# A change to a kernel

A Trainium2 kernel in raw Bass. Each change is traced through the code before it is run; then its result is given, and at the end why.

## The inputs

From the reference program:

~~~python
D_MODEL = 1024
BATCH = 1
SEQ = 256
DEPTH = 1
HEAD_DIM = 64
DSA_GROUPS = ((128, 1), (512, 4), (2048, 16))
DSA_HEADS_PER_GROUP = 4
DSA_HEADS = DSA_HEADS_PER_GROUP * len(DSA_GROUPS)
MOBA_HEADS = 8
MOBA_BLOCK = 256
MOBA_TOPK = 3
MOBA_Q_CHUNK = 64
D_FF = ((8 * D_MODEL // 3 + 127) // 128) * 128
DSA_WIDTH = DSA_HEADS * HEAD_DIM
MOBA_WIDTH = MOBA_HEADS * HEAD_DIM
DSA_OUT = DSA_HEADS_PER_GROUP * HEAD_DIM
IN_WIDTH = 3 * DSA_WIDTH + 3 * MOBA_WIDTH + 2 * D_MODEL
EPS = 1e-6
NEG = -1e30
f32 = jnp.float32
DEPTH_2 = 2
N_Q_A = 16
N_KV_A = 2
GROUP_A = N_Q_A // N_KV_A
WINDOW = 128
BLOCK = 128
N_H_B = 16
ROT_DIM = HEAD_DIM // 4
ROPE_THETA = 500000.0
D_FF_2 = -(-8 * D_MODEL // (3 * 256)) * 256
N_MIXERS = 2
N_A = (DEPTH_2 + 1) // 2
N_B = DEPTH_2 // 2
QKV_A = (N_Q_A + 2 * N_KV_A) * HEAD_DIM
QKV_B = 3 * N_H_B * HEAD_DIM
_drawn_inputs = setup_inputs
def setup_inputs(seed=0):
    out = dict(first_inputs(seed))
    for name, value in second_inputs(seed + 1).items():
        if name != "x":
            out[name + "_2"] = value
    return out
def setup_inputs(seed=0):
    import zlib
    import numpy as np
    out = dict(_drawn_inputs(seed))
    spreads = {}
    factors = {'norm_ffn1': 5.695,
     'norm_mix': 6.612,
     'norm_ffn2': 7.26,
     'norm_final': 2.768,
     'ada_b_2': 3.764,
     'norm1_g_2': 4.204,
     'q_norm_a_2': 8.0,
     'k_norm_a_2': 8.0,
     'sinks_a_2': 32.297,
     'norm2_g_2': 6.08}
    for name, (base, spread) in spreads.items():
        noise = np.random.default_rng([zlib.crc32(name.encode()), seed]).standard_normal(out[name].shape)
        drawn = base * np.exp(spread * noise) if base else spread * noise
        out[name] = __import__('jax').numpy.asarray(drawn.astype(out[name].dtype))
    for name, factor in factors.items():
        out[name] = (out[name] * factor).astype(out[name].dtype)
    return out
~~~

## The kernel

This version passes the check below. Parts that the changes do not touch are left out, as marked.

~~~python
import itertools
from contextlib import ExitStack
import numpy as np
import concourse.bass as bass
from concourse import mybir
ACT = mybir.ActivationFunctionType
ALU = mybir.AluOpType
AX = mybir.AxisListType
F32 = mybir.dt.float32
F32R = mybir.dt.float32r
I32 = mybir.dt.int32
P = 128
D = 1024
S = 256
KT = D // P
FF = 2816
NJ = FF // P
HD = 64
BIG = 1e30
EPS = 1e-6
THETA = 500000.0
GROUP = 2
NRAW = 4
NW = 8
# ... lines 25 to 30 stand in the diff
TWO_PI = (6.283203125, -1.7814338207244873e-05, -3.4822063010864213e-09)
MOD_9 = (3.0615234375, 0.0004667043685913086, -2.3415095640189065e-08)
MOD_20 = (0.3367919921875, 3.403425216674805e-05, 1.0915450765480728e-09)
def ffn_units(i):
    g, u, d = (x + str(i) for x in "gud")
    out = [("tm", "gu" + str(i), k) for k in range(KT)]
    for j in range(4, NJ):
        out += [("fm", g, j), ("fm", u, j)] + ([("tm", d, j - KT)] if j >= KT else [])
    return out + [("tm", d, j) for j in range(NJ - KT, NJ)]
def ada_units(lo, hi):
    return [("ada", v, k) for v in range(lo, hi) for k in range(KT)]
def spread(units, ada, start=13, end=8):
# ... lines 43 to 82 left out
NEXT_NORM = {0: 1, 1: 3, 2: 5}
# ... lines 84 to 89 left out
class Signal:
    def __init__(self, sem, step=1):
        self.sem, self.step, self.n, self.at, self.counted = sem, step, 0, {}, False
    def tick(self, *events):
        self.n += self.step
        for event in events:
            event = event if isinstance(event, tuple) else (event,)
            assert self.at.get(event, self.n) == self.n, event
            self.at[event] = self.n
        self.at[()] = self.n
        return self.sem, self.step
    def of(self, *event):
        return self.sem, self.at[event] if self.counted else self.at.get(event, 1)
# ... lines 103 to 107 left out
    def wait_ge(self, sem, value):
        if self.seen.get(id(sem), 0) < value:
            self.seen[id(sem)] = value
            self.e.wait_ge(sem, value)
# ... lines 112 to 114 left out
def program(nc: bass.Bass, io, out):
    ctx = ExitStack()
    sb = lambda name, shape, dt=F32: ctx.enter_context(nc.sbuf_tensor(name, shape, dt))
# ... lines 118 to 124 left out
    XH, XL = X2[:, :, 0, :], X2[:, :, 1, :]
    HH, HL = sb("hh", [P, KT, S], F32R), sb("hl", [P, KT, S], F32R)
    WH, WL = sb("wh", [P, NW, D], F32R), sb("wl", [P, NW, D], F32R)
# ... lines 128 to 134 left out
    ARENA = 7160
    arena = sb("arena", [P, ARENA + 5896])
    PS = ctx.enter_context(nc.psum_tensor("ps", [P, 8 * 512], F32))
    AR = lambda off, n: arena[:, off:off + n]
    VEC = [AR(ARENA + D * i, D) for i in range(5)]
    bank = lambda b, n=512, off=0: PS[:, 512 * b + off:512 * b + off + n]
    halves = lambda x: [x[:, 0:512], x[:, 512:1024]]
    RES, XN = [halves(res[t]) for t in range(2)], [halves(xn[t]) for t in range(2)]
    GAIN = [halves(gain_sb[:, i, :]) for i in range(2)]
# ... lines 144 to 168 left out
    FINAL = [halves(AR(2048, D)), halves(AR(0, D))]
# ... lines 170 to 207 left out
    junk = {q: halves(a) for q, a in JUNK.items()}
    junk[2] = halves(MPT)
# ... lines 210 to 222 left out
    N = {u: n for n, u in enumerate(weights)}
# ... lines 224 to 232 left out
    def final_rows(q, t):
        return FINAL[t] if q == 3 else XN[t]
    vectors = nc.dram_tensor("vectors", (len(VECTORS), D), F32, kind="Internal").ap()
    raw_in = [signal(f"raw{i}", 16) for i in range(NRAW)]
    first_in = [signal(f"first{i}", 16) for i in range(FIRST)]
# ... lines 238 to 240 left out
    c_in, angle_in, turn_in, window_in = (signal(s, 16) for s in ("c", "angle", "turn", "window"))
# ... lines 242 to 245 left out
    formed = signal("formed")
    w_hi, w_lo = signal("w_hi"), signal("w_lo")
# ... lines 248 to 250 left out
    vec = signal("vec")
# ... lines 252 to 254 left out
        g, at = i // GROUP, i % GROUP
# ... lines 256 to 259 left out
    def vector_there(v):
        return vector_in[v % 5].of(v)
    def vector_free(v):
        if v < 7:
            return formed.of("p tiles", "w", 15)
        return vec.of({7: "gated", 8: "gained", 9: "out", 10: "gated", 11: "gained"}[v], 4 if v < 10 else 5, 1, 1)
    def mm(e, o, a, b, start, stop):
        return e.matmul(o, a, b, start=start, stop=stop)
    def sync(sp):
# ... lines 269 to 281 left out
        def vector_back(v):
# ... lines 283 to 285 left out
            e.dma_start(VEC[v % 5], vectors[v:v + 1, :].partition_broadcast(P)).then_inc(*vector_in[v % 5].tick(v))
        def table(i):
            e.dma_start(TAB[i % 2], io["tables"][i]).then_inc(*tab_in[i % 2].tick(i))
        e.dma_start(RES[0][0], halves(io["x"][0:P, :])[0]).then_inc(*x_in[0].tick())
# ... lines 290 to 293 left out
        for c in range(2):
            e.dma_start(RES[1][c], halves(io["x"][P:2 * P, :])[c]).then_inc(*x_in[2 + c].tick())
# ... lines 296 to 301 left out
        for g in range(NRAW, n_groups):
            for u in units[(g - NRAW) * GROUP:(g - NRAW + 1) * GROUP]:
                if u[0] == "ada":
                    sp.wait_ge(*ada.of(*u[1:]))
                else:
                    sp.wait_ge(*w_lo.of(N[u]))
# ... lines 308 to 334 left out
                e.dma_start(head_gain[:, HD:2 * HD], io["qk_gain"][1:2, :].partition_broadcast(P)).then_inc(*turn_in.tick())
                sp.wait_ge(*pooled.of("pair"))
                for i, c in enumerate((q_scale, k_scale)):
                    for half in range(2):
                        e.dma_start(c[HD * half + 16:HD * half + HD, :], io["qk_col"][i, :, :]).then_inc(*turn_in.tick())
                e.dma_start(neg_sink, io["sinks"].partition_broadcast(P)).then_inc(*turn_in.tick("all"))
            if g in out_after:
                columns_out(out_after[g])
            if g in back_after:
                vector_back(back_after[g])
            if g == window_at + 5:
                sp.wait_ge(*vec.of("out", 3, 1, 1))
# ... lines 347 to 354 stand in the diff
        sp.wait_ge(out_in.sem, out_in.n)
    def tensor(pe):
        e = pe.e
        evicted = {b: [] for b in range(8)}
        taken = [0]
        def claim(b):
            for s in evicted[b]:
                pe.wait_ge(*s)
            evicted[b] = None
        def take(tag):
            n = taken[0]
            assert weights[n] == tag, (weights[n], tag)
            taken[0] += 1
            return n
        def feature_major_parts(tag, q, b):
            n = take(tag)
            claim(b)
            place[tag] = b
            pe.wait_ge(*w_hi.of(n))
            for half in range(2):
# ... lines 375 to 377 left out
                for k in range(4 * half, 4 * half + 4):
                    mm(e, bank(b), WH[:, n % NW, P * k:P * k + P], X2[:, k, :, :], k == 0, False)
            pe.wait_ge(*w_lo.of(n))
            for k in range(KT):
                i = mm(e, bank(b, S), WL[:, n % NW, P * k:P * k + P], XH[:, k, :], False, k == KT - 1)
            i.then_inc(*formed.tick(("used", n), tag))
        def x_side(q):
            event = lambda k, t: ("x", q, t, k // 4) if q else ("first", t, k // 2)
            return lambda k, t: (XH[:, k, P * t:P * t + P], XL[:, k, P * t:P * t + P],
                                 x_hi.of(*event(k, t)), x_lo.of(*event(k, t)))
        def token_major(n, side, k, t, c, first, last, base, *events):
            xh, xl, hi, lo = side(k, t)
            b, cs = base + 2 * t + c, slice(512 * c, 512 * c + 512)
            if first:
                claim(b)
            pe.wait_ge(*hi)
            pe.wait_ge(*w_hi.of(n))
            mm(e, bank(b), xh, WH[:, n % NW, cs], first, False)
            pe.wait_ge(*w_lo.of(n))
            mm(e, bank(b), xh, WL[:, n % NW, cs], False, False)
            pe.wait_ge(*lo)
            i = mm(e, bank(b), xl, WH[:, n % NW, cs], False, last)
            if events:
                i.then_inc(*formed.tick(*events))
        def transposed(src, ready, b, *event):
            claim(b)
            place[event] = b
            pe.wait_ge(*ready)
            for i in range(4):
# ... lines 407 to 413 stand in the diff
            groups += [list(range(n_k - tail, n_k))] if tail else []
            for g, group in enumerate(groups):
                got = {i: take(tags[i]) for i in group}
                at_end = tail and g == len(groups) - 1
                for t in range(2):
                    if prelude and g == 0:
                        prelude(t)
                    order = [(c, i) for c in range(2) for i in group] if at_end else [(c, i) for i in group for c in range(2)]
                    for c, i in order:
                        if at_end and mid and (t, c) == (1, 1):
                            mid(i - group[0])
# ... lines 425 to 437 stand in the diff
                transposed(final_rows(q, t)[half], vec.of("out", q, t, half), b, "x", q, t, half)
                evicted[b] = [x_lo.of("x", q, t, half)]
        def first_move(t, turn):
            for j in range(4):
                b = next(turn)
                claim(b)
                place["first", t, j] = b
                pe.wait_ge(*vec.of("out", 0, t, j // 2))
                for i in range(2):
                    at = P * (2 * (j % 2) + i)
                    z = e.transpose(bank(b, P, P * i), XN[t][j // 2][:, at:at + P], ident[:])
                z.then_inc(*formed.tick(("first", t, j), *([("x", 0, t, j // 2)] if j % 2 else [])))
                evicted[b] = [x_lo.of("first", t, j)]
        def boundary(q, turn):
            def mid(x):
                if x == 2:
                    move(q, 0, turn)
            return mid
# ... lines 456 to 462 stand in the diff
            turn = early = itertools.cycle([0, 1, 2, 3])
            if q == 0:
                first_move(0, turn)
            phase([("tm", "gu" + str(i), k) for k in range(KT)], x_side(q), list(range(KT)), TAIL, 0, "gu" + str(i), turn,
                  lambda t, c: vec.of("rows", i, t) if c else acted.of("wide", i, t), base=4,
                  before_last=lambda: move(q, 1, turn) if q else first_move(1, turn))
            h_side = lambda k, t: (HH[:, k % KT, P * t:P * t + P], HL[:, k % KT, P * t:P * t + P],
                                   x_hi.of("h4", i, t) if k < 4 else x_hi.of("h", i, k),
                                   x_lo.of("h4", i, t) if k < 4 else x_lo.of("h", i, k))
            for j in range(4, NJ):
                if j == KT:
                    turn = high
                b = next(turn)
                feature_major_parts(("fm", g, j), q, b)
                evicted[b] = [vec.of("gate", i, j)]
                if j == 4:
                    for t in range(2):
                        b = next(turn)
                        transposed(xn[t], vec.of("rows", i, t), b, "rows", i, t)
                        evicted[b] = [x_lo.of("h4", i, t)]
                b = next(turn)
                feature_major_parts(("fm", u, j), q, b)
                evicted[b] = [vec.of("up", i, j)]
                if j >= KT:
                    n = take(("tm", d, j - KT))
                    for t in range(2):
                        for c in range(2):
                            events = [("used", n), ("h free", i, j)] if (t, c) == (1, 1) else []
# ... lines 491 to 497 stand in the diff
            def quarter(t):
                b = next(turn)
                claim(b)
                place["quarter", q, t] = b
                for h, n in enumerate(pair):
                    pe.wait_ge(*w_hi.of(n))
                    pe.wait_ge(*w_lo.of(n))
                    for kk in range(4):
                        k, cs = 4 * h + kk, slice(256 * kk, 256 * kk + 256)
                        xh, xl, hi, lo = x_side(q)(k, t)
                        pe.wait_ge(*hi)
                        mm(e, bank(b, 256), xh, WH[:, n % NW, cs], k == 0, False)
                        mm(e, bank(b, 256), xh, WL[:, n % NW, cs], False, False)
                        pe.wait_ge(*lo)
                        i = mm(e, bank(b, 256), xl, WH[:, n % NW, cs], False, k == KT - 1)
                    if h or t:
                        i.then_inc(*formed.tick(*([("quarter", q, t)] if h else []), *([("used", n)] if t else [])))
                evicted[b] = [acted.of("v rest", t)]
            pair += [take(("tq", "v1", i)) for i in range(2)]
            phase([("tm", "v1", k) for k in range(KT)], x_side(q), list(range(KT)), 3, 0, "v1", turn,
                  lambda t, c: vec.of("v1", t) if c else acted.of("v1", t), before_last=lambda: move(q, 1, turn), prelude=quarter)
            def projection(name, m):
                b = next(turn)
# ... lines 521 to 524 left out
            def pair_values(j):
                kind, hp, t = M_PAIRS[j]
                if t == 0:
                    claim(4)
# ... lines 529 to 541 left out
            turn = itertools.cycle([7, 5, 6])
            for k in range(len(M_PAIRS) + 2):
                if k < len(M_PAIRS):
# ... lines 545 to 547 left out
                    for b in banks:
                        claim(b)
                    for g in range(M_GROUPS[kind]):
# ... lines 551 to 554 left out
                        for half in range(2):
                            at, rows = pair_scores(k, half) + w * g, slice(HD * half, HD * half + HD)
# ... lines 557 to 568 left out
                if 0 <= j < len(M_PAIRS):
                    n_v = pair_width(j) // P
                    for c in range(-(-2 * n_v // 4)):
                        b = next(turn)
                        claim(b)
# ... lines 574 to 580 left out
            turn = itertools.cycle([4, 5, 6, 7])
            def upward(name, m):
# ... lines 583 to 587 left out
                b = next(turn)
                claim(b)
                place["up", name, m] = b
                pe.wait_ge(*w_hi.of(n))
                pe.wait_ge(*w_lo.of(n))
                for k in range(kt):
# ... lines 594 to 596 left out
                    mm(e, bank(b, S), WH[:, n % NW, at:at + P], HH[:, t0 + k, :], k == 0, False)
                    mm(e, bank(b, S), WL[:, n % NW, at:at + P], HH[:, t0 + k, :], False, False)
                    z = mm(e, bank(b, S), WH[:, n % NW, at:at + P], HL[:, t0 + k, :], False, k == kt - 1)
                z.then_inc(*formed.tick(("up", name, m), *([("used", n)] if m % per == per - 1 else [])))
# ... lines 601 to 607 left out
            phase([("tm", "w_out", k) for k in range(KT)], merged_side, list(range(KT)), 0, TAIL, "w_out", turn, residual(2),
                  mid=boundary(2, turn))
        def sliding(q):
# ... lines 611 to 613 left out
            def quarter(t):
                b = 4 + t
                claim(b)
                place["quarter", q, t] = b
                for h, n in enumerate(pair):
                    pe.wait_ge(*w_hi.of(n))
                    pe.wait_ge(*w_lo.of(n))
                    for kk in range(4):
                        k, cs = 4 * h + kk, slice(256 * kk, 256 * kk + 256)
                        xh, xl, hi, lo = x_side(q)(k, t)
                        pe.wait_ge(*hi)
                        mm(e, bank(b, 256), xh, WH[:, n % NW, cs], k == 0, False)
                        mm(e, bank(b, 256), xh, WL[:, n % NW, cs], False, False)
                        pe.wait_ge(*lo)
                        i = mm(e, bank(b, 256), xl, WH[:, n % NW, cs], False, k == KT - 1)
                    if h or t:
                        i.then_inc(*formed.tick(*([("quarter", q, t)] if h else []), *([("used", n)] if t else [])))
                evicted[b] = [acted.of("kv", t), vec.of("head", t, 16)]
            def queries(k, t, c):
                n = N["tm", "qkv2", k]
                events = ([("qkv2", t, c)] if k == KT - 1 else []) + ([("used", n)] if (t, c) == (1, 1) else [])
                token_major(n, x_side(q), k, t, c, k == 0, k == KT - 1, 0, *events)
# ... lines 636 to 639 left out
            def outward(k, t, c):
                n = N["tm", "wo_a", k]
                events = ([("wo_a", t, c)] if k == KT - 1 else []) + ([("used", n)] if (t, c) == (1, 1) else [])
                token_major(n, y_side, k, t, c, k == 0, k == KT - 1, 0, *events)
                if k == KT - 1:
                    evicted[2 * t + c] = [residual(4)(t, c)]
            def turn_k():
# ... lines 647 to 651 left out
                z.then_inc(*formed.tick(("turn k",)))
                evicted[b] = [acted.of("k")]
            def turn_q(t, c, b):
# ... lines 655 to 659 left out
                z.then_inc(*formed.tick(("turn q", t, c)))
# ... lines 661 to 754 left out
        def stick(q):
            turn = itertools.cycle([4, 5, 6, 7])
# ... lines 757 to 782 left out
            def subtract_sums(p):
                z = score_bank(p)
                pe.wait_ge(*acted.of("tri"))
                for s, half in ((sh, x_hi), (sl, x_lo)):
                    pe.wait_ge(*half.of("sp", p))
                    for h in range(2):
                        e.matmul(bank(z + h, 384), tri[:], s[:, 384 * h:384 * h + 384], start=False, stop=True, skip_group_check=True)
                        x = e.matmul(bank(z + h, P, P), neg_ones[:], s[:, 384 * h + 256:384 * h + 384], start=False, stop=True,
                                     skip_group_check=True)
# ... lines 792 to 807 left out
            turn = itertools.cycle([5, 6, 7])
# ... lines 809 to 827 left out
            def last_outward(k, t, c):
                n = N["tm", "wo_b", k]
                events = ([("wo_b", t, c)] if k == KT - 1 else []) + ([("used", n)] if (t, c) == (1, 1) else [])
# ... lines 831 to 857 left out
    def vector(dv):
        e = dv.e
        split = [0]
        def low_half(n):
            src = raw(weights[n])[0]
            dv.wait_ge(*w_hi.of(n))
            e.tensor_tensor(WL[:, n % NW, :], src, WH[:, n % NW, :].bitcast(F32), ALU.subtract).then_inc(*w_lo.tick(n))
        def condition(v, k):
# ... lines 866 to 870 left out
            e.tensor_tensor_reduce(out=src, in0=src, in1=cond, scale=1.0, scalar=column_bias[:, at_:at_ + 1], op0=ALU.mult,
                                   op1=ALU.add, accum_out=column[:, at_:at_ + 1]).then_inc(*ada.tick((v, k)))
            if k == KT - 1 and VECTORS[v][1] in (SC1, SC2):
                dv.wait_ge(*ada.of(v, k))
                c, g = column[:, KT * v:KT * v + KT], column_gain[:, KT * (v // 3):KT * (v // 3) + KT]
                e.scalar_tensor_tensor(c, c, 1.0, g, ALU.add, ALU.mult).then_inc(*vec.tick(("column", v)))
# ... lines 877 to 884 left out
        def at(n, limit=None):
            low_to(n + LEAD - 1 if limit is None else limit)
        def x_low(q, t):
            for half in range(2):
                dv.wait_ge(*x_hi.of("x", q, t, half))
                ps = bank(place["x", q, t, half]).rearrange("p (f c) -> p f c", f=4)
                cut = lambda x: x[:, 4 * half:4 * half + 4, P * t:P * t + P]
                e.tensor_tensor(cut(XL), ps, cut(XH).bitcast(F32), ALU.subtract).then_inc(*x_lo.tick(("x", q, t, half)))
        def first_rows(t, c):
            dv.wait_ge(*x_in[2 * t + c].of())
            dv.wait_ge(*pooled.of("power", 0, t))
            e.tensor_scalar(XN[t][c], RES[t][c], rstd[t][:, 0:1], 32.0, ALU.mult, ALU.mult).then_inc(*vec.tick(("out", 0, t, c)))
        def first_low(t, j):
            dv.wait_ge(*first_gain_in.of())
            dv.wait_ge(*x_hi.of("first", t, j))
            for k in range(2 * j, 2 * j + 2):
                cut = lambda x: x[:, k, P * t:P * t + P]
                i = e.scalar_tensor_tensor(cut(XL), bank(place["first", t, j], P, P * (k % 2)), first_gain[:, k:k + 1],
                                           cut(XH).bitcast(F32), ALU.mult, ALU.subtract)
            i.then_inc(*x_lo.tick(("first", t, j), *([("x", 0, t, j // 2)] if j % 2 else [])))
        def residual(q, t, c, name):
            r, b = RES[t][c], bank(2 * t + c)
            dv.wait_ge(*formed.of(name, t, c))
            if q in FACTOR:
                e.scalar_tensor_tensor(r, b, FACTOR[q], r, ALU.mult, ALU.add).then_inc(*vec.tick(("sum", q, t, c)))
                return
            v = GATE[q]
            dv.wait_ge(*vector_there(v))
            if (q, t) == (4, 0):
                dv.wait_ge(*formed.of("values", "w", 12 + c))
            e.tensor_tensor(XN[t][c], b, halves(VEC[v % 5])[c], ALU.mult).then_inc(*vec.tick(("gated", q, t, c)))
            if c:
                if q == 4:
                    dv.wait_ge(*acted.of("res", t, c))
                dv.wait_ge(*vec.of("gated", q, t, c))
                e.tensor_tensor(RES[t][c], RES[t][c], XN[t][c], ALU.add).then_inc(*vec.tick(("sum", q, t, c)))
        def gained(q, t, c):
            r, x = RES[t][c], XN[t][c]
            if q in GAIN_FOR:
# ... lines 924 to 926 left out
                e.scalar_tensor_tensor(x, r, 32.0, GAIN[slot][c], ALU.mult, ALU.mult).then_inc(*vec.tick(("gained", q, t, c)))
            elif q == 3:
                dv.wait_ge(*vec.of("both"))
                dv.wait_ge(*vec.of("sum", q, t, c))
                e.scalar_tensor_tensor(FINAL[t][c], r, 32.0, halves(BOTH)[c], ALU.mult, ALU.mult).then_inc(
                    *vec.tick(("gained", q, t, c)))
            else:
                v = SCALE[q]
                dv.wait_ge(*vector_there(v))
                dv.wait_ge(*(vec if c else pooled).of("sum", q, t, c))
                e.scalar_tensor_tensor(x, r, 32.0, halves(VEC[v % 5])[c], ALU.mult, ALU.mult).then_inc(
                    *vec.tick(("gained", q, t, c)))
        def mean_square(q, t):
            dv.wait_ge(*acted.of("square", q, t, 1))
            e.tensor_scalar(msq[t], ssq[t][:, 0:1], ssq[t][:, 1:2], float(D * EPS), ALU.add, ALU.add).then_inc(
                *vec.tick(("msq", q, t)))
        def product(t, c):
# ... lines 944 to 946 left out
            e.tensor_tensor(XN[t][c], RES[t][c], GAIN[1][c], ALU.mult).then_inc(*vec.tick(("product", t, c)))
        def normalised(q, t, meanwhile=None):
            if meanwhile is not None:
                low_to(meanwhile)
            if q == 3:
                dv.wait_ge(*vec.of("msq", q, t))
                dv.wait_ge(*acted.of("final square", t, 0))
                e.scalar_tensor_tensor(msf[t][:, 0:1], msq[t], float(D * EPS), ssf[t][:, 0:1], ALU.mult, ALU.add).then_inc(
# ... lines 955 to 957 left out
                e.tensor_tensor(msf[t][:, 1:2], msf[t][:, 0:1], ssf[t][:, 1:2], ALU.add).then_inc(*vec.tick(("final msq", t)))
# ... lines 959 to 962 left out
            for c in range(2):
                x = final_rows(q, t)[c]
                dv.wait_ge(*vec.of("gained", q, t, c))
                if q in SHIFT:
                    dv.wait_ge(*vector_there(SHIFT[q]))
# ... lines 968 to 971 left out
        def boundary(q, name, n):
            for c in range(2):
                residual(q, 0, c, name)
                if (q, c) == (3, 1):
                    product(0, c)
                gained(q, 0, c)
            mean_square(q, 0)
            normalised(q, 0)
            residual(q, 1, 0, name)
            x_low(q, 0)
            gained(q, 1, 0)
            residual(q, 1, 1, name)
            gained(q, 1, 1)
            mean_square(q, 1)
            normalised(q, 1, n + 4)
# ... lines 987 to 992 left out
        def ffn(i, q):
# ... lines 994 to 1007 left out
            for t in range(2):
# ... lines 1009 to 1011 left out
                e.tensor_tensor(xn[t][:, 0:512], wide[t], bank(5 + 2 * t), ALU.mult).then_inc(*vec.tick(("rows", i, t)))
            for j in range(4, NJ):
                at(N["fm", g, j])
                if j == 4:
                    for t in range(2):
                        dv.wait_ge(*x_hi.of("h4", i, t))
                        cut = lambda x: x[:, 0:4, P * t:P * t + P]
                        e.tensor_tensor(cut(HL), bank(place["rows", i, t]).rearrange("p (f c) -> p f c", f=4),
                                        cut(HH).bitcast(F32), ALU.subtract).then_inc(*x_lo.tick(("h4", i, t)))
# ... lines 1021 to 1023 left out
                e.tensor_tensor(gate_sum[j % 2], gate_part[j % 2], bank(place["fm", g, j], S), ALU.add).then_inc(
# ... lines 1025 to 1029 left out
                e.tensor_tensor(up_sum[j % 2], up_part[j % 2], bank(place["fm", u, j], S), ALU.add).then_inc(
# ... lines 1031 to 1037 left out
                e.tensor_tensor(prod[j % 2], silu[j % 2], up_sum[j % 2], ALU.mult).then_inc(*vec.tick(("prod", i, j)))
# ... lines 1039 to 1042 left out
                if (i, j) == (1, 20):
                    dv.wait_ge(*acted.of("final gain"))
                    dv.wait_ge(*vector_there(0))
                    e.tensor_tensor(BOTH, gain_sb[:, 1, :], VEC[0], ALU.mult).then_inc(*vec.tick(("both",)))
# ... lines 1047 to 1050 left out
        def angles():
# ... lines 1052 to 1085 left out
            mid = nearest(near, 2.0 ** -9)
# ... lines 1087 to 1101 left out
            e.tensor_scalar(both_angles[:, 16:32], both_angles[:, 0:16], 0.5, None, ALU.mult).then_inc(*vec.tick(("angles",)))
# ... lines 1103 to 1108 left out
        def inverse_of(total, inverse, *event):
            e.reciprocal(inverse, total).then_inc(*vec.tick(event))
            dv.wait_ge(*vec.of(*event))
        def mixer(q):
# ... lines 1113 to 1120 left out
            def combined(name, m):
# ... lines 1122 to 1126 left out
                e.scalar_tensor_tensor(dst, bank(place["fm", name, m], S), factor, dst, ALU.mult, ALU.add).then_inc(
# ... lines 1128 to 1135 left out
            for k in range(len(M_PAIRS) + 2):
                if k < len(M_PAIRS):
# ... lines 1138 to 1140 left out
                    for half in range(2):
# ... lines 1142 to 1144 left out
                        else:
                            i_tab, off = 4 + h // 3, 384 * (h % 3)
# ... lines 1147 to 1183 left out
            for m in range(KT):
                for name in "ab":
# ... lines 1186 to 1192 left out
                    e.tensor_tensor(MTMP[m % 2][name == "b"], bank(place["up", name, m], S), gate_at[2 * m + (name == "b")],
                                    ALU.mult).then_inc(*vec.tick(("up", name, m)))
# ... lines 1195 to 1199 left out
        def sliding(q):
            n = N["tq", "qkv2", 0]
            def scales(t, h0, n, squares):
                cols = slice(18 * t + h0, 18 * t + h0 + n)
                dv.wait_ge(*acted.of("head square", t, h0))
                e.tensor_reduce(ss[:, cols], heads(squares), axis=AX.X, op=ALU.add).then_inc(*vec.tick(("head sum", t, h0)))
                dv.wait_ge(*vec.of("head sum", t, h0))
                e.tensor_scalar(ss[:, cols], ss[:, cols], float(HD * EPS), None, ALU.add).then_inc(*vec.tick(("head ss", t, h0)))
            def turned_heads(t, h0, n, src, with_turn):
                cols = slice(18 * t + h0, 18 * t + h0 + n)
                dst = heads(QK[t][:, HD * h0:HD * (h0 + n)])
                dv.wait_ge(*pooled.of("head power", t, h0))
                e.tensor_tensor(dst, heads(src), rs[:, cols].unsqueeze(2).to_broadcast([P, n, HD]), ALU.mult).then_inc(
# ... lines 1213 to 1224 left out
                e.tensor_tensor(x2, parts[2], parts[3], ALU.add).then_inc(*vec.tick(("turned", t, h0)))
# ... lines 1226 to 1238 left out
            def y_low(g):
                t, x = g // 2, g % 2
                dv.wait_ge(*x_hi.of("yw", t, x))
                cut = lambda z: z[:, 4 * x:4 * x + 4, P * t:P * t + P]
                e.tensor_tensor(cut(HL), spread_out.rearrange("p (f c) -> p f c", f=4), cut(HH).bitcast(F32),
                                ALU.subtract).then_inc(*x_lo.tick(("yw", t, x)))
            def weighted(g):
                dv.wait_ge(*formed.of("values", "w", 4 * g + 3))
                dv.wait_ge(*acted.of("spread", g))
                e.tensor_tensor(spread_out, spread_out, bank(Y_BANK[g]), ALU.mult).then_inc(*vec.tick(("y", "w", g)))
            lows = (1, 2, 3, 8, 10, 11, 12, 13)
            for i in range(19):
# ... lines 1251 to 1266 left out
                if i - 1 in (3, 7, 11, 15):
                    c = slice(8 * (i // 4 - 1), 8 * (i // 4 - 1) + 8)
# ... lines 1269 to 1278 left out
                if i in (5, 9, 13, 17):
                    g = i // 4 - 1
                    c = slice(8 * g, 8 * g + 8)
                    dv.wait_ge(*acted.of("sink", g))
                    dv.wait_ge(*acted.of("p", "w", 4 * g + 3, 1))
                    e.tensor_tensor(total_w[:, c], total_w[:, c], extra_w[:, c], ALU.add).then_inc(*vec.tick(("total", g)))
# ... lines 1285 to 1294 left out
                if i in (4, 8):
                    scales(1, 2 * i - 8, 8, XN[1][i // 4 - 1])
# ... lines 1297 to 1321 left out
        def stick(q):
            n = N["tm", "v3", 0]
            low_to(n + TAIL - 1)
            x_low(q, 1)
            for k in range(TAIL, KT):
# ... lines 1327 to 1330 left out
            def masked(p):
# ... lines 1332 to 1334 left out
                e.tensor_tensor(v, v, unseen.unsqueeze(1).unsqueeze(1).to_broadcast([P, 2, 2, P]), ALU.add).then_inc(
                    *vec.tick(("masked", p)))
            def terms(p, between=None):
# ... lines 1338 to 1341 left out
                e.scalar_tensor_tensor(by_head(ksp[p % 2]), score_pair(p)[:, :, 0:384], 0.0, by_head(kab[p % 2]), ALU.max,
                                       ALU.add).then_inc(*vec.tick(("terms", p)))
# ... lines 1344 to 1347 left out
            def y_low(m):
                lo, hi = ((HL, HH) if m < 5 else (XL, XH))
                dv.wait_ge(*x_hi.of("yk", m))
                e.tensor_tensor(lo[:, m % 5, :], bank(4, 256), hi[:, m % 5, :].bitcast(F32), ALU.subtract).then_inc(
                    *x_lo.tick(("yk", m)))
            def combined(name, m):
                dst = kqk[m % 4][name == "k3"]
                dv.wait_ge(*acted.of(name, m))
                e.scalar_tensor_tensor(dst, bank(place["fm", name, m], S), 0.125 if name == "q3" else 1.0, dst, ALU.mult,
                                       ALU.add).then_inc(*vec.tick((name, m)))
# ... lines 1358 to 1375 left out
            low_to(N["tm", "wo_b", KT - TAIL] + 4)
# ... lines 1377 to 1400 left out
        low_to(2)
        mean_square(0, 1)
        for c in range(2):
            first_rows(1, c)
        low_to(3)
        for j in range(2, 4):
            first_low(0, j)
        ffn(0, 0)
        mixer(1)
        ffn(1, 2)
        sliding(3)
# ... lines 1412 to 1429 stand in the diff
        def high_to(n):
            while done[0] <= min(n, len(weights) - 1):
                m = done[0]
                src, there = raw(weights[m])
                ac.wait_ge(*there)
                if m >= NW:
                    ac.wait_ge(*formed.of("used", m - NW))
                e.activation(WH[:, m % NW, :], src, ACT.Copy).then_inc(*w_hi.tick(m))
                done[0] += 1
        def at(n, limit=None):
            high_to(n + LEAD if limit is None else limit)
# ... lines 1441 to 1446 left out
        def first_high(t, j):
            ac.wait_ge(*first_gain_in.of())
            ac.wait_ge(*formed.of("first", t, j))
            for k in range(2 * j, 2 * j + 2):
                i = e.activation(XH[:, k, P * t:P * t + P], bank(place["first", t, j], P, P * (k % 2)), ACT.Copy,
                                 scale=first_gain[:, k:k + 1])
            i.then_inc(*x_hi.tick(("first", t, j), *([("x", 0, t, j // 2)] if j % 2 else [])))
        def square(q, t, c):
# ... lines 1455 to 1460 left out
            e.activation(junk[q][c], RES[t][c], ACT.Square, accum_out=ssq[t][:, c:c + 1]).then_inc(
                *acted.tick(("square", q, t, c)))
            if q == 3:
                ac.wait_ge(*(vec if (t, c) == (0, 1) else pooled).of("product", t, c))
                ac.wait_ge(*acted.of("square", q, t, c))
                e.activation(junk[q][c], XN[t][c], ACT.Square, accum_out=ssf[t][:, c:c + 1]).then_inc(
                    *acted.tick(("final square", t, c)))
        def boundary(q, n):
            square(q, 0, 0)
            square(q, 0, 1)
            x_high(q, 0)
            square(q, 1, 0)
            high_to(n + 4)
            square(q, 1, 1)
            high_to(n + 5)
        def ending(tags, tail):
            for u in tags[:len(tags) - tail]:
                at(N[u])
            n = N[tags[-1]]
            at(n, n - tail + NW)
            return n
        def ffn(i, q):
            g, u, d = (x + str(i) for x in "gud")
            n = N["tm", "gu" + str(i), 0]
            high_to(n + TAIL - 1)
# ... lines 1486 to 1490 left out
            for k in range(TAIL, KT):
# ... lines 1492 to 1498 left out
            for j in range(4, NJ):
# ... lines 1500 to 1530 left out
            n = ending([("tm", d, j) for j in range(NJ - KT, NJ)], TAIL)
            if i < 3:
                boundary(NEXT_NORM[i], n)
# ... lines 1534 to 1617 left out
        def sliding(q):
            n = N["tq", "qkv2", 0]
            high_to(n + 6)
            def square_q(t, c):
                ac.wait_ge(*formed.of("qkv2", t, c))
                ac.wait_ge(*acted.of("res", t, c))
                e.activation(XN[t][c], bank(2 * t + c), ACT.Square).then_inc(*acted.tick(("head square", t, 8 * c)))
# ... lines 1625 to 1636 left out
            for t in range(2):
                for c in range(2):
                    ac.wait_ge(*pooled.of("power", 3, t))
                    ac.wait_ge(*vec.of("gained", 3, t, c))
                    e.activation(RES[t][c], XN[t][c], ACT.Copy, scale=rstd[t][:, 0:1]).then_inc(*acted.tick(("res", t, c)))
# ... lines 1642 to 1645 left out
            ac.wait_ge(*formed.of("turn k"))
            e.activation(keys, bank(7, S), ACT.Copy, scale=k_scale).then_inc(*acted.tick(("k",)))
            def q_turned(t, c):
                ac.wait_ge(*formed.of("turn q", t, c))
                e.activation(AR(4 * S * c, 4 * S).rearrange("p (f c) -> p f c", f=4)[:, :, P * t:P * t + P],
                             bank(place["turn q", t, c]).rearrange("p (f c) -> p f c", f=4), ACT.Copy, scale=q_scale).then_inc(
# ... lines 1652 to 1701 left out
        def stick(q):
# ... lines 1703 to 1742 left out
            def y_high(m):
                hi = HH if m < 5 else XH
                ac.wait_ge(*formed.of("values", "k", m))
                e.activation(hi[:, m % 5, :], bank(4, 256), ACT.Copy).then_inc(*x_hi.tick(("yk", m)))
# ... lines 1747 to 1768 left out
        e.dma_start(RES[0][1], halves(io["x"][0:P, :])[1]).then_inc(*x_in[1].tick())
# ... lines 1770 to 1788 left out
    def gpsimd(po):
# ... lines 1790 to 1800 left out
        def gated_sum(q, t):
            po.wait_ge(*vec.of("gated", q, t, 0))
            if q == 4:
                po.wait_ge(*acted.of("res", t, 0))
            e.tensor_tensor(RES[t][0], RES[t][0], XN[t][0], ALU.add).then_inc(*pooled.tick(("sum", q, t, 0)))
# ... lines 1806 to 1815 left out
        for m in range(KT):
            po.wait_ge(*vec.of("up", "b", m))
            e.tensor_tensor(MTMP[m % 2][0], MTMP[m % 2][0], MTMP[m % 2][1], ALU.add).then_inc(*pooled.tick(("up sum", m)))
# ... lines 1819 to 1824 left out
        e.tensor_scalar(neg_sink, neg_sink, -1.0, None, ALU.mult).then_inc(*pooled.tick(("sinks",)))
# ... lines 1826 to 1833 left out
        for t in range(2):
            for c in range(1 + t):
# ... lines 1836 to 1838 left out
                e.tensor_tensor(XN[t][c], RES[t][c], GAIN[1][c], ALU.mult).then_inc(*pooled.tick(("product", t, c)))
            power(3, t)
        def head_power(t, h0, n):
            cols = slice(18 * t + h0, 18 * t + h0 + n)
            po.wait_ge(*vec.of("head ss", t, h0))
            e.tensor_tensor(rs[:, cols], ss[:, cols], mhalf[:, 0:n], ALU.pow).then_inc(*pooled.tick(("head power", t, h0)))
        def turned_heads(h0):
# ... lines 1846 to 1855 left out
            e.tensor_tensor(x2, parts[2], parts[3], ALU.add).then_inc(*pooled.tick(("turned", 1, h0)))
# ... lines 1857 to 1985 left out
~~~

## The check

Each version is built for the chip and then run in the instruction-level simulator with its race detector on. The run must end, and the outputs must be finite and agree with the reference within bounds. A version can fail by a data race, a semaphore race, a deadlock, NaN or inf, wrong values, a read of memory that it has not written, or a refusal by the build. The simulator fills memory that was never written with NaN and refuses most reads of bytes that still belong to an earlier tile. The race detector takes semaphore waits and drains, with what follows from them, as order. Queue order serves between TensorE's matmuls and transposes, except in the row-tile case below; on another engine it does not order a compute instruction's write after an earlier compute instruction's read, whatever the distance. It also counts as data races, when nothing orders them, two engines on one PSUM bank and 32-partition quadrant, reads included; two matmuls from different row tiles of one tiling mode into one bank and quadrant; and two Pool instructions in which different Q7 cores both read or both write the same 16 partitions, the cores being counted from each operand's start partition. A wait on an engine's compute instruction covers its earlier compute instructions. Most reads of SBUF or PSUM bytes last written under another tensor's name are refused, padding included.

## Change 1, to the kernel above

~~~diff
--- before.py
+++ after.py
@@ -25,6 +25,7 @@
 LEAD = NW - 2
 FIRST = 2
 TAIL = 5
+LAST = ((0, 384), (384, 128))
 SH1, SC1, G1, SH2, SC2, G2 = range(6)
 VECTORS = [(l, v) for l in range(2) for v in (SC1, SH1, G1, SC2, SH2, G2)]
 GAINS = ("norm_mix", "norm_ffn2", "norm_final")
@@ -347,8 +348,7 @@
                 e.dma_start(mask, io["window"]).then_inc(*window_in.tick())
         for t in range(2):
             for c in range(2):
-                cols = 256 if (t, c) == (1, 1) else 512
-                for at in range(0, 512, cols):
+                for at, cols in (LAST if (t, c) == (1, 1) else ((0, 512),)):
                     sp.wait_ge(*vec.of("store", t, c, at))
                     e.dma_start(halves(out[P * t:P * t + P, :])[c][:, at:at + cols], RES[t][c][:, at:at + cols]).then_inc(
                         *out_in.tick())
@@ -407,7 +407,7 @@
                 x = e.transpose(bank(b, P, P * i), src[:, P * i:P * i + P], ident[:])
             x.then_inc(*formed.tick(event))
         def phase(tags, side, ks, head, tail, name, turn, evictions, first=True, base=0, before_last=None, mid=None,
-                  prelude=None):
+                  prelude=None, split=False):
             n_k = len(ks)
             groups = [list(range(head))] if head else []
             groups += [[i] for i in range(head, n_k - tail)]
@@ -425,13 +425,33 @@
                         if before_last and g == 0 and (t, c, i) == (0, 0, group[-1]):
                             before_last()
                         events = []
+                        if split and at_end and (t, c) == (1, 1):
+                            continue
                         if i == n_k - 1:
                             events.append((name, t, c))
                         if (t, c) == (1, 1):
                             events.append(("used", got[i]))
-                        token_major(got[i], side, ks[i], t, c, first and i == 0, i == n_k - 1, base, *events)
+                        ends = i == n_k - 1 or (split and (t, c, i) == (1, 1, n_k - tail - 1))
+                        token_major(got[i], side, ks[i], t, c, first and i == 0, ends, base, *events)
                         if i == n_k - 1:
                             evicted[base + 2 * t + c] = [evictions(t, c)]
+                if split and at_end:
+                    for (off, cols), b in zip(LAST, (base + 3, 4)):
+                        if b == 4:
+                            claim(b)
+                        cs = slice(512 + off, 512 + off + cols)
+                        for i in group:
+                            xh, xl, hi, lo = side(ks[i], 1)
+                            n, o = got[i], bank(b, cols, off)
+                            pe.wait_ge(*hi)
+                            pe.wait_ge(*w_hi.of(n))
+                            fresh = b == 4 and i == group[0]
+                            e.matmul(o, xh, WH[:, n % NW, cs], start=fresh, stop=True, skip_group_check=True)
+                            pe.wait_ge(*w_lo.of(n))
+                            e.matmul(o, xh, WL[:, n % NW, cs], start=False, stop=True, skip_group_check=True)
+                            pe.wait_ge(*lo)
+                            z = e.matmul(o, xl, WH[:, n % NW, cs], start=False, stop=True, skip_group_check=True)
+                        z.then_inc(*formed.tick((name, 1, 1, off)))
         def move(q, t, turn):
             for half in range(2):
                 b = next(turn)
@@ -456,7 +476,7 @@
         def residual(q):
             return lambda t, c: vec.of("sum" if q in (1, 2, 3) else "gated", q, t, c)
         def stored(t, c):
-            return vec.of("store", t, c, 256 if (t, c) == (1, 1) else 0)
+            return vec.of("store", t, c, 0)
         def ffn(i, q, after):
             g, u, d = (x + str(i) for x in "gud")
             high = itertools.cycle([4, 5, 6, 7])
@@ -491,7 +511,7 @@
                             token_major(n, h_side, j - KT, t, c, j == KT, False, 0, *events)
             ks = list(range(NJ - KT, NJ))
             phase([("tm", d, j) for j in ks], h_side, ks, 0, TAIL, "d" + str(i), turn, after, first=False,
-                  mid=boundary(NEXT_NORM[i], turn) if i < 3 else None)
+                  mid=boundary(NEXT_NORM[i], turn) if i < 3 else None, split=i == 3)
         def mixer(q):
             turn = itertools.cycle([4, 5, 6, 7])
             pair = []
@@ -1412,18 +1432,23 @@
         ffn(2, 4)
         stick(5)
         ffn(3, 6)
-        for t in range(2):
-            for c in range(2):
-                dv.wait_ge(*formed.of("d3", t, c))
-                dv.wait_ge(*vector_there(11))
-                cols = 256 if (t, c) == (1, 1) else 512
-                for where in range(0, 512, cols):
-                    cut = lambda x: x[:, where:where + cols]
-                    e.tensor_tensor(cut(XN[t][c]), bank(2 * t + c, cols, where), cut(halves(VEC[11 % 5])[c]), ALU.mult).then_inc(
-                        *vec.tick(("gated", 7, t, c, where)))
-                    dv.wait_ge(*vec.of("gated", 7, t, c, where))
-                    e.tensor_tensor(cut(RES[t][c]), cut(RES[t][c]), cut(XN[t][c]), ALU.add).then_inc(
-                        *vec.tick(("store", t, c, where)))
+        def gated_part(t, c, b, where, cols, *event):
+            cut = lambda x: x[:, where:where + cols]
+            e.tensor_tensor(cut(XN[t][c]), bank(b, cols, where), cut(halves(VEC[11 % 5])[c]), ALU.mult).then_inc(
+                *vec.tick(("gated", 7, *event)))
+            dv.wait_ge(*vec.of("gated", 7, *event))
+            e.tensor_tensor(cut(RES[t][c]), cut(RES[t][c]), cut(XN[t][c]), ALU.add).then_inc(*vec.tick(("store", *event)))
+        dv.wait_ge(*vector_there(11))
+        dv.wait_ge(*formed.of("used", N["tm", "d3", NJ - TAIL - 1]))
+        gated_part(1, 1, 3, *LAST[1], 1, 1, "early")
+        for t, c in ((0, 0), (0, 1), (1, 0)):
+            dv.wait_ge(*formed.of("d3", t, c))
+            gated_part(t, c, 2 * t + c, 0, 512, t, c, 0)
+        for (where, cols), b in zip(LAST, (3, 4)):
+            dv.wait_ge(*formed.of("d3", 1, 1, where))
+            if where:
+                dv.wait_ge(*vec.of("store", 1, 1, "early"))
+            gated_part(1, 1, b, where, cols, 1, 1, where)
     def scalar(ac):
         e = ac.e
         done = [0]
~~~

### Trace

1. Hunks in order.
   - `LAST = ((0, 384), (384, 128))`: a Python constant.
   - `sync`: the stores of `RES[1][1]` become 384 and 128 columns, on `vec` events `("store",1,1,0)` and `("store",1,1,384)`.
   - `phase` signature: gains `split`.
   - `phase` body: skips the (1,1) tail matmuls, sets `ends` at i = n_k-tail-1, and adds a loop over banks `base+3` and 4 with `formed` events `(name,1,1,off)`.
   - `stored`: now always offset 0.
   - `ffn`: passes `split=i == 3`.
   - `vector`: the final section becomes `gated_part`, with an early read of bank 3 columns 384:512, then banks 0, 1, 2, then bank 3 columns 0:384 and bank 4 columns 384:512.

2. Store hunk. Vector ticks `("store",t,c,0)` for (0,0), (0,1), (1,0), then `("store",1,1,0)` and `("store",1,1,384)`. Sync waits on exactly these. The (1,1) DMAs cover 0:384 and 384:512, 512 columns in all. Every name resolves.

3. Groups for d3. n_k = 8, head = 0, tail = 5, so the groups are [0], [1], [2], [3,4,5,6,7], with ks 14..21. In the first trip (i=0, d3 14) `token_major` writes banks 0..3, `first=False`, so nothing is claimed. For i=2 (d3 16) at (1,1), `ends` is true, so the last matmul into bank 3 has stop=True and ticks `("used", N[d3 16])`. Vector waits on `N["tm","d3",NJ-TAIL-1]` = 22-5-1 = 16, the same event. The partial sum is closed and complete when the early read starts.

4. Are the dropped `("used", got[i])` events for d3 17..21 needed? `high_to` waits on `("used", m - NW)` with m at most len(weights)-1, so the last 8 weights are never asked for. `ffn_units` ends with d14..d21, and d3 is the last phase issued. The printed waits do not need those five. `("d3",1,1)` without an offset is no longer waited on by the printed vector code either.

5. Arithmetic. Bank 3 columns 384:512 hold everything through d3 16. The early part multiplies that by the gate and adds it to `RES`. The tail for those columns goes to bank 4 with `fresh` at i=3: start=True once, then accumulation over 17..21. The later part multiplies by the same gate and adds. The sum matches the old one apart from rounding. Bank 3 columns 0:384 keep accumulating with start=False. By the Trainium skill's PSUM page, `first_mm` clears only its own bank's bits, and the start=True is in bank 4, so bank 3's bits stay set.

6. Bank 4's claim. From j=8 `turn = high`, cycling 4,5,6,7 with two banks per j: j=8 takes 4,5, j=9 takes 6,7, j=20 takes 4,5, j=21 takes 6,7. So `evicted[4]` is `[vec.of("gate", 3, 20)]`, a real list, and `claim(4)` waits for that gate sum. The last printed reader of bank 4 is covered. Output `bank(4,128,384)` stays within one bank, 128 fp32 columns.

7. `XN` and `RES` columns 384:512 are written twice on Vector. The second pass first waits on `vec.of("store",1,1,"early")`, which orders it after the early add. `gated_part` waits on its own gated tick before the add. These close.

8. Bank 3 between the early read and the tail writes. The reader is `e.tensor_tensor(cut(XN[t][c]), bank(b, cols, where), ...)` with b=3, where=384, on all 128 partitions. It is ordered after matmul i=2 by `formed.of("used", ...)`. The next writers of bank 3 are the split matmuls for `b = base + 3 = 3`, columns 0:384, all partitions. What orders these after the read? Columns are disjoint, but the check works per bank and quadrant.
   The PE waits in the split loop are `hi`, `w_hi.of(n)`, `w_lo.of(n)`, `lo`, and `claim(b)` only `if b == 4`. Bank 3 comes first in the zip and has no claim. Nor would the later `claim(4)` help, since it asks for the gate sum of j=20.

9. Does one of those waits imply the early read transitively?
   - `w_lo` is ticked by Vector in `low_half`. A wait on it covers only earlier Vector instructions. The final section follows `ffn(3, 6)` and contains no `low_half` or `low_to`, so every `w_lo` tick for d3 17..21 comes before the early read in Vector's stream.
   - `lo` for these ks is `x_lo.of("h", 3, k)`. Its producer lines are left out, but the final Vector section ticks no `x_lo`.
   - `w_hi` comes from Scalar's `high_to`, which waits on raw data and `formed` used-events, not on `vec` store or gated events.
   - The tail matmuls before the split, (0,0), (0,1) and (1,0), go through `token_major` with first=False and claim nothing; `mid` is None for i=3.
   The `("gated",7,1,1,"early")` and `("store",1,1,"early")` ticks are consumed in the printed code only by Vector itself.

10. Does distance help? Tail work on banks 0, 1, 2 is 3 x 5 x 3 = 45 matmuls before bank 3 is touched again, so in time the 128-column read probably ends well before. The detector, though, takes semaphore waits and drains as order, not elapsed time. The Trainium skill's PSUM page likewise says engines on one bank and quadrant must be semaphore-guarded by bank × quadrant, not by address. The pair stays unordered on every schedule.

11. Remaining places. Vector's read of bank 3 columns 0:384 waits on `("d3",1,1,0)`, ticked on the last bank 3 matmul, while the PE goes on in bank 4: different banks, no clash. Vector's reads of banks 0..2 follow their own `("d3",t,c)` ticks and the PE does not return to them. No cycle of waits appears: the PE waits on nothing from the final Vector section. Operands are legal: fp32 PSUM input with SBUF input on Vector, SBUF output; DMA reads SBUF only.

12. Weighing. Values, event names and deadlock checks close. The one fault is the early Vector read of bank 3 against the PE's first split matmul into bank 3 with no semaphore path between them. It rests on printed lines and does not depend on the schedule. Expected: a PSUM bank data race on bank 3 between Vector and TensorE.

Verdict before the run: it fails with a data race (chance of passing: 7 in 100).

### Result

The version failed with a data race.

~~~text
PsumBankConflict: PSUM bank conflict (core 0): PE WRITE(ps) and the earlier DVE READ(ps) both use PSUM bank 3, partitions 0-31, and nothing orders them: the earlier instruction is DVE instruction #1384 and engine PE is only synchronized with DVE instructions through #1383.
Prior Instruction I-10781 : DVE TensorTensor wait:S[sem_formed]>=583 out=[dt.float32@xn1_set+896:[[1024, 128], [1, 128]]] in=[dt.float32@ps_set+1920:[[4096, 128], [1, 128]], dt.float32@arena_set+9080:[[13056, 128], [1, 128]]] op=AluOpType.mult  update:S[sem_vec]++1
Current Instruction I-8212 :  PE Matmult out=[dt.float32@ps_set+1536:[[4096, 128], [1, 384]]] in=[dt.float32r@wh_set+1536:[[8192, 128], [1, 384]], dt.float32r@hh_set+384:[[2048, 128], [1, 128]]] start_tensor_calc=False stop_tensor_calc=True tile_size=(128, 128) tile_position=(0, 0) 
~~~

## Trying a fix

Steps 8 and 9 found it: DVE #1384, I-10781, reads `ps_set+1920`, bank 3 columns 384:512; PE I-8212 writes `ps_set+1536` knowing DVE only through #1383. A PE wait on the early gated tick, before the bank 3 tail, is missing; `claim(4)` comes too late.

~~~diff
--- before.py
+++ after.py
@@ -440,4 +440,6 @@
                         if b == 4:
                             claim(b)
+                        else:
+                            pe.wait_ge(*vec.of("gated", 7, 1, 1, "early"))
                         cs = slice(512 + off, 512 + off + cols)
                         for i in group:
~~~

The tick sits on the multiply that reads bank 3, so the wait orders that read before every split matmul there. The new risk is a cycle: the multiply needs vector 11, the end of `ffn(3, 6)` on Vector and the used event of d3 16, which the PE ticks before the wait. The printed waits need nothing from the split loop; the left-out DMA and Vector lines likely need nothing either. Bank 4 already has its claim, and the later reads have their own events. Chance of passing: 90 in 100.

The patched version passed the check.

The patched version passed, so no race, deadlock or wrong value remained in the simulated run; it was not run on a chip. The patch cures the fault: the awaited tick belongs to the multiply that reads bank 3. The split and the early part stay, and the PE gives up only the freedom to enter the bank 3 tail before that multiply ends. The forecast guessed at left-out DMA and Vector lines; the pass shows no cycle through them.

## Why change 1 failed

The rule that decides the case stands in the check and in the Trainium skill's PSUM page: accesses of two engines are kept apart by bank and 32-partition quadrant, so disjoint columns do not help.

In the kernel before the change, Vector read bank 3 in its final section only after `formed.of("d3", t, c)`, the end of the bank's last accumulation, so no PE write followed the read.

On a chip the PSUM page makes overlapping accesses a `PSUM_COLLISION` with wrong data. Forty-five tail matmuls lie between d3 17's start and the bank 3 write, so overlap looks unlikely, but nothing forbids it (not run).

The trace in hindsight. Steps 8 and 9 decided it, and they hold. Recounts hold: 22-5-1 = 16, 3 x 5 x 3 = 45, and bank 4 last taken by the gate of j = 20. Step 9 rested partly on left-out lines, the producers of `x_lo.of("h", 3, k)`, and it did not follow the `hi` wait, `x_hi.of("h", 3, k)`, whose producers are left out too; the message settled both, since it gives the PE no knowledge of DVE past #1383. Step 10's view that elapsed matmuls give no order is confirmed for the detector; the chip's timing remains not run. The patched version passed with a single added wait, so the first fault hid no second one that the check reports.

To carry over. When a reader is moved into the middle of a PSUM accumulation, check that the next matmul into that bank and quadrant is ordered after the read, by its own wait or through others, even where its columns are disjoint.
